# A change to a kernel

A Trainium2 kernel in raw Bass. Each change is traced through the code before it is run; then its result is given, and at the end why.

## The inputs

From the reference program:

~~~python
D_MODEL = 1024
BATCH = 1
SEQ = 512
DEPTH = 2
N_MEM = 256
N_MIXERS = 2
N_A = (DEPTH + 1) // 2
N_B = DEPTH // 2
MIX_WIDTH = D_MODEL
MEM_HEADS = 4
MEM_HEAD_DIM = MIX_WIDTH // 4 // MEM_HEADS
MEM_WIDTH = MEM_HEADS * MEM_HEAD_DIM
MIXER_WIDTH = MIX_WIDTH - MEM_WIDTH
GLA_HEADS = 4
GLA_DV = MIXER_WIDTH // GLA_HEADS
GLA_DK = GLA_DV // 2
GLA_HK = GLA_HEADS * GLA_DK
GLA_GATE_RANK = 16
GLA_GATE_TAU = 16.0
GLA_CHUNK = 64
GLA_IN = 2 * GLA_HK + MIXER_WIDTH + GLA_GATE_RANK + MEM_WIDTH + MIX_WIDTH
DIL_GROUPS = ((128, 1), (512, 4), (2048, 16))
DIL_HEADS = 6
DIL_HEAD_DIM = MIXER_WIDTH // DIL_HEADS
DIL_IN = len(DIL_GROUPS) * 3 * MIXER_WIDTH + MEM_WIDTH + MIX_WIDTH
ROPE_THETA = 500000.0
ROPE_DIM = DIL_HEAD_DIM // 4
NORM_EPS = 1e-6
CTX_LEN = 256
GRID_W = 64
HG_WIDTH = D_MODEL // 2
HG_DIM = 128
HG_HEADS = HG_WIDTH // HG_DIM
CHUNK = 64
DA_WIDTH = D_MODEL // 4
DA_HEADS = 4
DA_V = DA_WIDTH // DA_HEADS
DA_QK = DA_V // 2
Q_BLOCK = 128
FT_GROUPS = 4
def setup_inputs(seed=0):
    out = dict(first_inputs(seed))
    for name, value in second_inputs(seed + 1).items():
        if name != "x":
            out[name + "_2"] = value
    return out
def setup_inputs(seed=0):
    import zlib
    import numpy as np
    out = dict(_drawn_inputs(seed))
    spreads = {}
    factors = {'mem_norm_w': 8.0,
     'norm_w': 2.813,
     'b_gate': 2.694,
     'gla_norm_w': 5.505,
     'norm_g_2': 3.02,
     'hg_lb_logits_2': 8.0,
     'hg_onorm_2': 8.0,
     'da_subln_2': 8.0}
    for name, (base, spread) in spreads.items():
        noise = np.random.default_rng([zlib.crc32(name.encode()), seed]).standard_normal(out[name].shape)
        drawn = base * np.exp(spread * noise) if base else spread * noise
        out[name] = __import__('jax').numpy.asarray(drawn.astype(out[name].dtype))
    for name, factor in factors.items():
        out[name] = (out[name] * factor).astype(out[name].dtype)
    return out
~~~

## The kernel

This version passes the check below. Parts that the changes do not touch are left out, as marked.

~~~python
import math
import itertools
from collections import Counter
from contextlib import ExitStack
import numpy as np
import concourse.bass as bass
from concourse import mybir
F32 = mybir.dt.float32
F32R = mybir.dt.float32r
BF16 = mybir.dt.bfloat16
U16 = mybir.dt.uint16
U32 = mybir.dt.uint32
# ... lines 13 to 40 left out
        lo, hi = CW[name]
# ... lines 42 to 97 left out
        self.steps, self.count = [], Counter()
    def add(self, kind, *key):
        self.count[kind] += 1
        self.steps.append((kind, self.count[kind], key))
        return self.count[kind]
class Ring:
    def __init__(self, *aps):
        self.aps, self.until, self.busy, self.i = list(aps), [() for _ in aps], [False] * len(aps), 0
# ... lines 106 to 116 left out
        self.until[j], self.busy[j] = points, False
# ... lines 118 to 120 left out
    def wait_ge(self, name, value):
        if self.met.get(name, 0) < value:
            self.met[name] = value
            self.o.wait_ge(self.sems(name), value)
    def wait_all(self, points):
        for name, value in points:
            self.wait_ge(name, value)
# ... lines 128 to 131 left out
    def activation(self, out, in_, func, **kw):
        need = ACT_SET.get(func)
        if need is not None and need != self.loaded:
            self.o.preload_act_table_set(need)
            self.loaded = need
        return self.o.activation(out, in_, func, **kw)
# ... lines 138 to 151 left out
    for _ in range(start):
        next(follow, None)
    due = 0
    for _ in lead:
# ... lines 156 to 159 left out
    for _ in follow:
# ... lines 161 to 163 left out
    for _ in lead:
# ... lines 165 to 171 left out
        self.slot, self.view, self.ready, self.until, self.loads = slot, view, ready, until, loads
class Proj:
    def __init__(self, out, pairs, need, until, copies, free, beside=None):
        self.beside = beside
        self.out, self.pairs, self.need, self.until, self.copies, self.free = out, pairs, need, until, copies, free
# ... lines 177 to 181 left out
        self.banks, self.until, self.hn = (0, 1, 2, 3), (), None
# ... lines 183 to 185 left out
        self.pair, self.turn, self.out, self.need, self.vneed = pair, turn, out, [], []
        self.state, self.q_ready, self.steps, self.lv, self.am, self.slots = {}, {}, [], {}, {}, {}
        self.cum, self.kt, self.dec, self.begun, self.multiplied, self.ended, self.gneed = {}, {}, {}, False, False, False, None
def build(nc, A, out, dump=None):
    with ExitStack() as ctx:
        made = {}
        def sem(name):
            if name not in made:
                made[name] = ctx.enter_context(nc.semaphore("s_" + name))
            return made[name]
        PS = ctx.enter_context(nc.psum_tensor("PS", [128, 8, 512], F32))[:, :, :]
        top = [-(-nc.sbuf_base // 32) * 32]
        def at(name, offset, cols, dt=F32):
# ... lines 199 to 204 left out
        BMOD = sb("BMOD", 96)
        MOD = sb("MOD", 2 * 96)
# ... lines 207 to 210 left out
        XC = sb("XC", 2048)
# ... lines 212 to 214 left out
        WR = sb("WR", 2 * 4096)
# ... lines 216 to 218 left out
        AR_AT = top[0]
        ARN = (nc.sbuf_usable_end - AR_AT) // 4
        AR = at("AR", AR_AT, ARN)
        XSP = nc.dram_tensor("x_spill", (128, 6144), F32, kind="Internal").ap()
        class Arena:
            def __init__(self, base=AR, size=ARN, at=0):
                self.at, self.base, self.size = at, base, size
            def get(self, cols):
                assert self.at + cols <= self.size, (self.at, cols, self.size)
                self.at += cols
                return self.base[:, self.at - cols:self.at]
# ... lines 230 to 232 left out
        ident, ones, eps = con("ident"), con("ones"), con("eps")[:, 0:1]
# ... lines 234 to 257 left out
        bank = lambda b: PS[:, b, :]
# ... lines 259 to 262 left out
        P = Plan()
        wslots = {i: WR[:, 4096 * i:4096 * (i + 1)] for i in range(2)}
        wslots.update({f"q{i}": WR[:, 1024 * i:4096] for i in range(4)})
        wuntil, wloads, wturn = {i: () for i in wslots}, Counter(), [0]
# ... lines 267 to 273 left out
        def fence():
            return P.add("fence")
        def load(src, kt, n, slot=None):
            if slot is None:
                slot = wturn[0] % 2
# ... lines 279 to 286 left out
        def load_flat(ap, cols):
            slot = wturn[0] % 2
# ... lines 289 to 293 left out
        def proj(out_, pairs, chunk, need, until, copies, free=(), beside=None, hold=False):
# ... lines 295 to 304 left out
        def count_copies(p):
            for eng, *_ in p.copies:
                count = copies_a if eng == "a" else copies_d
# ... lines 308 to 318 left out
        def tok(act_k, i, chunk, c0, n, ring, need, dst, eng, scale=None, free=(), K=8):
# ... lines 320 to 324 left out
        def feat(act_k, lo, hi, chunk, c0, m, ring, need, dst, eng, scale=None, free=(), K=8):
# ... lines 326 to 357 left out
        P.add("setup")
        ar = Arena()
        KV = ar.get(2 * 1024)
        first_base = ar.at
# ... lines 362 to 370 left out
        def mem_job(m, PB, PT, sring, tring, oring):
# ... lines 372 to 379 left out
            n = P.add("ma_x", m)
# ... lines 381 to 386 left out
            n = P.add("ma_t", m)
            tring.done(j, ("ma_c", n))
            PB.done(jp, ("ma_t", n))
# ... lines 390 to 396 left out
            n = P.add("ma_f", m)
            oring.done(j, ("ma_f", n))
# ... lines 399 to 402 left out
        def project_out(BRv, nb, tiles, gain, extra, W, copies, finish, need=None, r=None, between=None, free=()):
            def turned(i):
                points = []
                for a in range(0, nb, 4):
# ... lines 407 to 413 left out
                    t.n = P.add("turn", t)
                    turn_counts[t.eng] += 1
                    t.done = ("turn_" + t.eng, turn_counts[t.eng])
# ... lines 417 to 420 left out
            got = turned(tiles[0])
            for i in tiles:
                points, got = got, turned(i + 1) if i + 1 in tiles else None
                ps, bs = [], []
                for c, w in enumerate(W):
                    b = 4 + (2 * i + c) % 4
                    steps = proj(bank(b), [(src(k)[:, 128 * i:128 * i + 128], w.view[:, k, :]) for k in range(8)], w, points,
                                 out_until.get(b, ()), copies(i, c, bank(b)), free)
# ... lines 429 to 436 left out
        turn_counts, out_until = Counter(), {}
        def add_x(i, c, bk):
            o = X3[:, i, 512 * c:512 * c + 512]
            return [("d", o, bk, "add")]
        def out_weights(wout):
            return [load(wout[:, 512 * c:512 * c + 512], 8, 512) for c in range(2)]
# ... lines 443 to 451 stand in the diff
                c = len(chunks)
                if c < count:
# ... lines 454 to 490 stand in the diff
        P.add("ld", "gcon", WGU[0:16, :], A["w_gate_up"].rearrange("o a n -> (o a) n"), 0, ())
        P.add("ld", "gcon", R64, A["k_gla"][:, 0:512].bitcast(F32), 0, ())
        P.add("ld", "gcon", CAUSAL, A["k_gla"][:, 512:576], 0, ())
        wa = A["w_in_a"][0]
        split_slot()
        kvs = [[(A["w_memkv"][l][:, lo:lo + 256], 256) for lo in (0, 256)] for l in range(2)]
# ... lines 497 to 500 left out
        def fetch():
            if len(fetched) < len(some):
                ap, n = some[len(fetched)]
                fetched.append(load(ap, 8, n, ("q0", "q2")[len(fetched) % 2]))
# ... lines 505 to 510 left out
        mods = modulation(0, MODH, 7, [1] * 12)
# ... lines 512 to 521 left out
        def steps_of(out_, pairs, w, need, dst, eng, scale=None, free=(), halves=True):
            j, bk, until = fring.take()
            o = out_(bk)
            for p in proj(o, pairs, w, need, until, [(eng, dst, o, scale)], free):
                if halves:
# ... lines 527 to 529 left out
            if not halves:
# ... lines 531 to 534 left out
        def memkv(l, need, between=lambda: None):
            n = len(got)
            w = piece()
            for f in range(2):
                yield from steps_of(lambda bk: bk[:, 0:256], [(w.view[:, k, 128 * f:128 * f + 128], hk(k)[:, 512:768]) for k in range(8)], w, need,
                                    kT[l][:, f, :], eng_of(f), halves=False)
                between()
            w = piece()
            for i in range(2):
                yield from steps_of(lambda bk: bk[:, 0:256], [(hk(k)[:, 512 + 128 * i:640 + 128 * i], w.view[:, k, :]) for k in range(8)], w, need,
                                    vM[l][:, i, :], eng_of(i), halves=False)
# ... lines 546 to 552 left out
        def features(w, c0, m, dst, eng, scale=None):
            yield from steps_of(lambda bk: bk[0:m, 0:512], [(w.view[:, k, c0:c0 + m], hk(k)[:, 0:512]) for k in range(8)], w, ths[5], dst, eng, scale)
        def tokens(dst, eng, free=()):
            w = piece()
            for i in range(4):
                yield from steps_of(lambda bk: bk[:, 0:256], [(hk(k)[:, 128 * i:128 * i + 128], w.view[:, k, :]) for k in range(8)], w, ths[5],
                                    dst(i), eng(i), None, free, halves=False)
        def projections():
            yield from memkv(0, ths[1], next_norm)
            next_norm()
            P.add("setup2")
            yield from features(piece(), 0, 16, GL[0:16, :], "d")
            ready = got[-1:]
            for h in range(4):
                j, bk, until = fring.take()
                n = P.add("gl", h, bk[0:96, :], until, ready)
# ... lines 569 to 650 left out
        for _ in with_some(with_some(projections(), lanes, LANES), mods, 1.4, 5):
            pass
        for _ in with_some(lanes, mods, 1):
            pass
        for _ in mods:
# ... lines 656 to 663 left out
        ar = Arena(at=first_base)
# ... lines 665 to 669 left out
        for _ in range(2):
# ... lines 671 to 694 left out
        def parts_load(p, until=()):
            if p < len(SEQ):
                n = sum(w for _, w, _ in SEQ[p])
                slot = p % 2 if p else "first"
# ... lines 699 to 721 left out
        def three(w, of, c0, n, lo, hi, features=False):
# ... lines 723 to 744 left out
        def rec_bufs(K, V, nt, nd, mask, early, late, products, weights, decays):
            TT = 128 * nt
            def own(get):
                return dict(SP=[Ring(get(nt * V)) for _ in range(nd)], QH=[Ring(get(TT)) for _ in range(nd)], DEC=[Ring(decays.pop()) for _ in range(nd)])
            both = dict(KH=Ring(early(TT)), KT=[Ring(early(K * nt)) for _ in range(nd)], mask_need=mask)
# ... lines 750 to 754 left out
        def prepare(H, before=None):
# ... lines 756 to 910 left out
        for slot in range(2):
# ... lines 912 to 917 left out
        oring.until[0] = out_until[7]
# ... lines 919 to 942 left out
        def gate_job(ring):
            for at_ in range(19, 22):
                w, c0 = parts[at_], 384 * (at_ - 19)
# ... lines 946 to 1060 left out
        for _ in itertools.chain(mems, gates):
# ... lines 1062 to 1143 left out
        for l in range(2):
            both = l == 0
# ... lines 1146 to 1148 left out
            ar = Arena()
# ... lines 1150 to 1221 left out
            for b_ in range(2):
                def get(n, b_=b_):
                    if b_:
                        return X[:, 768 * n:768 * n + 768] if n < 5 else XC[:, 768 * (n - 5):768 * (n - 4)]
                    return EX[:, 768 * n:768 * n + 768] if n < 5 else ar.get(768)
# ... lines 1227 to 1231 left out
            set_until = [(), (("spill", spilled[0]),), ()]
            early, beside = Arena(at=early_at), Arena(at=ar.at, size=early_at)
# ... lines 1234 to 1253 left out
            def project(h, prr=prr, slots=None, after=None, both=both, l=l, sets=sets, heads=heads, th=th, set_until=set_until):
# ... lines 1255 to 1285 left out
                def one(n, lo, hi, last, o, got):
# ... lines 1287 to 1297 left out
                    if slots and last:
                        weights(n + 2)
                late_copies = slots is not None
# ... lines 1301 to 1311 left out
                ng = P.count["hg"]
                if slots is None:
                    w = load([(128 * j, 128, a) for j, a in enumerate(pieces(h)[3:])], 8, 256)
                    ws += [Chunk(w.slot, w.view[:, :, 128 * j:128 * j + 128], w.ready, w.until, ()) for j in range(2)]
                yield
                for i in range(6):
# ... lines 1318 to 1320 left out
                    if i == 4:
                        for d in range(2):
                            P.add("hl", LG[d], ng - 1 + d)
                        H.need += [("hl", P.count["hl"]), ("hg_k", ng), ("hq", nq)] + ([] if both else [("qzero", P.count["qzero"])])
# ... lines 1325 to 1332 left out
                    if i < nt and slots is None:
                        p = proj_now(bk[:, 0:256], [(hk(k)[:, 128 * i:128 * i + 128], w.view[:, k, :]) for k in range(8)], v, th, until, [cv, cg], free,
                                     hold=late_copies)
                    elif i < nt:
                        p = proj_now(bk[:, 0:128], x(v) + x(g), v, [g.ready, *th], until, [cv, cg], free, bk[:, 128:256], hold=late_copies)
                        wuntil[g.slot] = wuntil[v.slot]
# ... lines 1339 to 1343 left out
                if h == 2:
                    early_w[h + 1] = load(pieces(h + 1)[0], 8, 128, slots(h + 1)[0])
# ... lines 1346 to 1348 left out
                H.gneed = ("hv", P.count["hv"])
            def main(h, heads=heads, set_until=set_until):
                def ended():
                    heads[h].ended = True
                    set_until[h % 3] = (("hoe", P.count["hoe"]), ("ho", P.count["ho"]), ("hl_p", heads[h].weighed), ("hl_q", heads[h].weighed))
                yield from recur(heads[h], ended)
            by_quarter = lambda h: [quarters[(5 * h + j) % 2] for j in range(5)]
            def third_set(set_until=set_until):
                split_slot()
                set_until[2] = wuntil[1]
# ... lines 1359 to 1366 left out
            attention_stage(l, [4, 5, 0, 1, 2, 3] if both else [0, 1, 2, 3], QKT, DV, BR, PAs, PTds, SQ, fill)
            for _ in filling:
                pass
            fence()
            for d in range(2):
                P.add("ld", "mask", hb[0]["mask"][d].bitcast(U16), A["k_mask"][:, 512 * d:512 * d + 512], P.count["fence"], ())
            levels_first(heads[0])
            preps = [prepare(heads[h + 1], heads[h]) for h in range(3)] + [iter(())]
            early_w[2] = load(pieces(2)[0], 8, 128, by_quarter(2)[0])
            flow = itertools.chain(*[project(h, prr=hturn, slots=by_quarter, after=heads[0] if h == 3 else None) for h in (2, 3)])
            spare = ["q0"]
            def freed(heads=heads, spare=spare):
# ... lines 1379 to 1385 stand in the diff
            for _ in mods:
                pass
            join_slot()
            wuntil[1] = set_until[2]
            W = out_weights(A["w_out_2"][l])
            fence()
            n = P.count["fence"]
            P.add("ld", "spill", X, XSP[:, 0:4096], n, (("spill", spilled[0]),))
            spilled[0] += 16
            if both:
                P.add("ld", "spill", XC, XSP[:, 4096:6144], n, ())
                spilled[0] += 16
            xneed = [("spill", spilled[0])]
            TT = 128 * nt
            LO_AT, WC_AT, AC_AT = AR_AT + 4 * 6144, AR_AT + 4 * 12288, AR_AT + 4 * 18432
            HH = [at(f"HI{l}", HT_AT, 6144, F32R).rearrange("p (k n) -> p k n", k=8)[:, :, 0:TT], k3(at(f"LO{l}", LO_AT, 8 * TT, F32R), 8)]
            WC = at(f"WC{l}", WC_AT, 3 * 2048, F32R)
            AC = at(f"AC{l}", AC_AT, 8 * TT, F32R)
            assert 18432 + 8 * TT <= ARN
            Yf = AR[:, 0:nt * 1024].rearrange("p (i n) -> p i n", i=nt)
            SQs, TMs, DGs = ([AR[:, 18432 + 1024 * j + 512 * c:18944 + 1024 * j + 512 * c] for c in range(2)] for j in range(3))
            hn = [HNB, AR[:, 21504:22528]]
            tmps = [AR[:, 22528 + 512 * c:23040 + 512 * c] for c in range(2)]
# ... lines 1409 to 1418 left out
            def after_y(i, ps, bs, GV=GV, rows=rows, xneed=xneed, SQs=SQs, TMs=TMs, items=items, hn=hn, tmps=tmps, HH=HH, cols=cols, cneed=cneed, l=l):
                next(rows, None)
                gneed = [("rr_a", rr_counts["a"]), ("rr_d", rr_counts["d"])]
                n = P.add("rs", [bank(b) for b in bs], [p.n for p in ps], SQs, TMs, xt(i), GV[:, 0 if i < 4 else 1, :], [*gneed, *xneed])
# ... lines 1423 to 1439 left out
            fspans = [(0, 512), (512, 768)] if both else [(0, 512)]
# ... lines 1441 to 1446 left out
            def convert(kind, b, c):
# ... lines 1448 to 1453 left out
                if c == (3 if kind == "up" else 1):
                    wuntil[w.slot] = (("cv_d", n),)
# ... lines 1456 to 1464 left out
            drn = banks(6, 7) if both else banks(4, 5, 6, 7)
            ufree = {b_: [*tr.until[b_], *(("norm_m", 2 * items[-1].n),)] if b_ < 2 else [("norm_m", 2 * items[-1].n)] if b_ < 4 else list(out_until[b_]) for b_ in range(6)}
            for b_, j in zip((6, 7) if both else (4, 5, 6, 7), range(4)):
# ... lines 1468 to 1508 left out
            for kind, b, c in sched:
# ... lines 1510 to 1531 left out
                elif c == 0:
                    for _ in gating:
                        pass
                    halves = [conv.pop((kind, b, c_)) for c_ in range(2)]
# ... lines 1536 to 1538 left out
                    def ending(halves=halves, b=b, ja=ja, ac=ac, an=an, done={}, nu=tuple(x for b_ in (2, 3) for x in ufree[b_]), both=both, nt=nt, down=down,
                               Yf=Yf, GF=GF, fneed=fneed, yat=yat, JUNK=JUNK, hn1=hn1, cols=cols, cneed=cneed, ths=ths):
                        for i in range(nt + 3):
                            if i < nt:
                                for c_, (j, o, ready) in enumerate(halves):
                                    down(i, c_, b, o, ready, ac, an)
                            if 1 <= i <= nt:
                                done[i - 1] = add_normed(Yf[:, i - 1, :], i - 1, GF, [*fneed, ("dn_d", yat[i - 1, 0]), ("dn_d", yat[i - 1, 1])], JUNK)
                                if not both:
                                    P.add("store", i - 1, done[i - 1])
                            if both and 2 <= i <= nt + 1:
# ... lines 1550 to 1553 left out
                            if both and i >= 3:
# ... lines 1555 to 1559 left out
                    if not both:
                        for _ in follow:
                            pass
                    if both:
# ... lines 1564 to 1567 left out
        def pe_program(e):
            mm = lambda o, l, r, start, stop: e.o.matmul(o, l, r, start=start, stop=stop, skip_group_check=True)
            def turn(bk, ins):
                for i, a in enumerate(ins):
                    m = e.o.transpose(bk[0:a.shape[1], 128 * i:128 * i + a.shape[0]], a, ident[0:a.shape[0], 0:a.shape[0]])
                return m
# ... lines 1574 to 1577 left out
            def setup(n):
                e.wait_ge("const", CONST_N)
                turn(bank(0), [VR[0:VTOT, :], BR_[0:96, :], GR[0:4, 0:96], GR[0:5, 128:256]]).then_inc(sem("set_pe"))
            def fence(n):
                e.o.drain().then_inc(sem("fence"))
                e.wait_ge("fence", 4 * n)
            def norm2(n, v):
                for hf in range(2):
# ... lines 1586 to 1590 left out
                    turn(bank(v.banks[(u - 1) % len(v.banks)]), [hn[:, 128 * (4 * hf + k):128 * (4 * hf + k + 1)] for k in range(4)]).then_inc(sem("norm_t"))
            def pj0(n, p):
                e.wait_all(p.need)
                e.wait_all(p.until)
                half = len(p.pairs) // 2
                for k in range(half):
                    mm(p.out, *p.pairs[k], k == 0, False)
            def pj1(n, p):
                half = len(p.pairs) // 2
                out, first = (p.out, 0) if p.beside is None else (p.beside, half)
                for k in range(half, len(p.pairs)):
# ... lines 1602 to 1607 left out
            def ma_t(n, m):
                e.wait_ge("ma_e", n)
                e.wait_all(m.tb_until)
                turn(m.tb, [m.p[:, 128 * j:128 * j + 128] for j in range(2)]).then_inc(sem("ma_t"))
            def ma_o(n, m):
                e.wait_ge("ma_c", n)
                e.wait_all(m.ob_until)
                group(m.ob[:, 0:64], [(m.t[:, 128 * j:128 * j + 128], m.v[j]) for j in range(2)]).then_inc(sem("ma_o"))
            def turn_(n, t):
# ... lines 1617 to 1636 stand in the diff
                e.wait_ge("gcon", 48)
                mm(bk, WGU[0:16, 96 * h:96 * h + 96], GL[0:16, :], True, True).then_inc(sem("gl_p"))
            def hp3(n, H, d, a, b, kh, kt, bk, until, kt_until, ready):
                e.wait_ge(*ready)
                e.wait_all(until)
                turn(bk, [kh[0:H.K, 128 * i:128 * i + 128] for i in range(a, b)]).then_inc(sem("hp_t"))
            def hp4(n, H, some, bk, until):
# ... lines 1644 to 1667 left out
            def ho(n, H, i, bk, until):
# ... lines 1669 to 1676 left out
                for t in range(2):
                    for d in range(len(H.dirs)):
                        if i + t in H.state[d]["at"]:
                            e.wait_ge(*H.state[d]["at"][i + t])
# ... lines 1681 to 1687 left out
            def g3(n, g, bk, until):
                e.wait_ge("g_o", n)
                e.wait_all(until)
                turn(bk, [g.lg[:, 128 * i:128 * i + 128] for i in range(4)]).then_inc(sem("g_t"))
# ... lines 1692 to 1700 left out
            def g5(n, g, to, until, u):
                e.wait_ge(*g.turned)
# ... lines 1703 to 1708 left out
            def g6(n, g, i, bk, until):
                o = lambda t, lo: bk[lo:lo + 64, 192 * t:192 * t + 192]
                e.wait_ge(*g.masked)
                e.wait_ge(*g.at[3 if i == 0 else 6])
# ... lines 1713 to 1722 left out
            def qturn(n, ins, tb, until, ready, to, eng, free):
                e.wait_ge(*ready)
                e.wait_all(until)
                turn(tb, ins).then_inc(sem("qturn_p"))
# ... lines 1727 to 1732 left out
            def da_t(n, a, x, lo, hi, tb, until, eng):
                e.wait_ge("da_e", x)
                e.wait_all(until)
                turn(tb, [a.p[:, 128 * j:128 * j + 128] for j in range(lo, hi)]).then_inc(sem("da_t"))
# ... lines 1737 to 1744 left out
            def df_s(n, a):
                e.wait_ge("df_e", 2 * (n - 1))
                for lo, hi in a.spans:
                    b = 0 if lo == a.spans[0][0] else 1
                    for m_ in range(2):
                        m = e.o.matmul(bank(2 * m_ + b)[:, 0:hi - lo], a.q[m_], a.k[m_][:, lo:hi], start=True, stop=True)
                m.then_inc(sem("df_s"))
            def df_t(n, a):
# ... lines 1753 to 1755 left out
                for lo in range(0, a.nk, 4):
                    m = turn(bank(4 + lo // 4), [a.p[:, 128 * j:128 * j + 128] for j in range(lo, min(a.nk, lo + 4))])
                m.then_inc(sem("df_t"))
            def df_o(n, a):
                e.wait_ge("df_c", n)
                group(bank(5)[:, 256:320], [(a.t[:, 128 * j:128 * j + 128], a.v[j]) for j in range(a.nk)]).then_inc(sem("df_o"))
# ... lines 1762 to 1783 left out
            return dict(setup=setup, fence=fence, norm2=norm2, pj0=pj0, pj1=pj1, ma_s=ma_s, ma_t=ma_t, ma_o=ma_o, turn=turn_, mod_m=mod_m, mod_t=mod_t,
                        gl=gl, hp3=hp3, hp4=hp4, hl3=hl3, ho=ho, g3=g3, g4=g4, g5=g5, g6=g6, qturn=qturn, da_s=da_s, da_t=da_t, da_o=da_o, rr=rr, df_s=df_s,
                        df_t=df_t, df_o=df_o, up=up, dn=dn, dump=dumped(e))
        def act_program(e):
            def rstd(st, n, count, name, v):
                e.wait_ge(name, v)
                e.activation(st[:, n:2 * n], st[:, 0:n], ACT.Ln, scale=1.0 / count, bias=eps).then_inc(sem(name))
                e.wait_ge(name, v + 1)
                e.activation(st[:, n:2 * n], st[:, n:2 * n], ACT.Exp, scale=-0.5).then_inc(sem(name))
            def setup(n):
                e.wait_ge("const", CONST_N)
            def setup2(n):
# ... lines 1796 to 1804 left out
            def fence(n):
                e.o.drain().then_inc(sem("fence"))
                e.wait_ge("fence", 4 * n)
            def norm1(n, v):
# ... lines 1809 to 1814 left out
            def norm2(n, v):
                if v.split:
                    for hf in range(2):
# ... lines 1818 to 1823 left out
                        e.activation(hi, k3(v.tmps[hf]), ACT.Copy).then_inc(sem("norm_h"))
            def pj1(n, p):
                if not p.hold:
                    pjc(n, p)
            def pjc(n, p):
                for eng, to, bk, scale in p.copies:
                    if eng == "a":
                        e.wait_ge("pj", p.n)
                        e.wait_all(p.free)
                        e.activation(to, bk, ACT.Copy, scale=1.0 if scale is None else scale).then_inc(sem("pj_a"))
            def ma_x(n, m):
                st = stat(4, 8, n)
# ... lines 1836 to 1841 stand in the diff
                if t.eng == "a":
                    e.wait_ge("turn_p", n)
                    for j, (to, bk, scale) in enumerate(t.copies):
                        c = e.activation(to, bk, ACT.Copy, scale=1.0 if scale is None else scale)
                    c.then_inc(sem("turn_a"))
            def gl(n, h, bk, until, ready):
                z, m = LGA[0:96, h, :], TMP[0:96, :]
# ... lines 1849 to 1855 left out
            def hp1(n, H, d, kh, kh_until, dec, dec_until, qh, qh_until):
# ... lines 1857 to 1866 left out
            def hp3(n, H, d, a, b, kh, kt, bk, until, kt_until, ready):
                K = H.K
# ... lines 1869 to 1872 left out
                e.activation(o, i3, ACT.Copy).then_inc(sem("hp_v"))
# ... lines 1874 to 1892 left out
            def g3(n, g, bk, until):
                e.wait_ge("g_t", n)
                o = g.KT.rearrange("p (i n) -> p i n", i=4)
                e.activation(o, bk.rearrange("p (i n) -> p i n", i=4)[:, :, 0:96], ACT.Copy).then_inc(sem("g_v"))
# ... lines 1897 to 1904 left out
            def qturn(n, ins, tb, until, ready, to, eng, free):
                if eng == "a":
# ... lines 1907 to 1909 left out
                    e.activation(to, tb[:, 0:128 * w].rearrange("p (g n) -> p g n", g=w), ACT.Copy).then_inc(sem("qturn_a"))
# ... lines 1911 to 1915 left out
            def da_t(n, a, x, lo, hi, tb, until, eng):
                if eng == "a":
                    e.wait_ge("da_t", n)
                    e.wait_all(a.t_until)
                    e.activation(a.t[:, 128 * lo:128 * hi], tb[:, 0:128 * (hi - lo)], ACT.Copy).then_inc(sem("da_ca"))
# ... lines 1921 to 1925 left out
            def rr(n, gv, dg, g, bk, until, eng):
                if eng == "a":
                    e.wait_ge("rr_p", n)
                    e.activation(gv, bk, ACT.Copy).then_inc(sem("rr_a"))
# ... lines 1930 to 1950 left out
            def df_t(n, a):
                e.wait_ge("df_t", n)
                e.wait_ge("df_o", n - 2)
                for lo in range(0, a.nk, 4):
                    hi = min(a.nk, lo + 4)
                    m = e.activation(a.t[:, 128 * lo:128 * hi], bank(4 + lo // 4)[:, 0:128 * (hi - lo)], ACT.Copy)
# ... lines 1957 to 1973 left out
            def cvh(n, hi, src, ready, until):
                e.wait_ge(*ready)
                e.wait_all(until)
                e.activation(hi, src, ACT.Copy).then_inc(sem("cv_a"))
            def gt(n, v, pg, pu, up_n, until, late, a_until):
                e.wait_ge("up", up_n)
                e.wait_all(until)
                e.activation(v, pg, ACT.Silu).then_inc(sem("gt_s"))
                if late:
                    gt_end(n, late, a_until)
            def gt_end(n, late, a_until):
                hi, lo, v, m, _ = late
# ... lines 1986 to 1992 stand in the diff
            tt, ts, stt, copy = e.o.tensor_tensor, e.o.tensor_scalar, e.o.scalar_tensor_tensor, e.o.tensor_copy
            def setup(n):
                e.wait_ge("set_pe", 1)
                bk = bank(0)
                copy(VEC[:, 0:VTOT], bk[:, 0:VTOT]).then_inc(sem("set_d"))
                copy(BMOD, bk[:, 128:224]).then_inc(sem("set_d"))
                copy(MISC[0:96, 0:4], bk[0:96, 256:260]).then_inc(sem("set_d"))
                copy(MISC[:, 4:9], bk[:, 384:389]).then_inc(sem("set_d"))
                e.wait_ge("set_d", 4)
            def setup2(n):
                for l in range(2):
                    ts(MISC[:, 7 + l:8 + l], MISC[:, 7 + l:8 + l], 1.0 - LIN[l], None, ALU.mult).then_inc(sem("set_d"))
                e.wait_ge("more", 16 * len(MORE_LOADS))
# ... lines 2006 to 2037 left out
            def fence(n):
                e.o.drain().then_inc(sem("fence"))
                e.wait_ge("fence", 4 * n)
            def norm1(n, v):
# ... lines 2042 to 2044 left out
            def norm2(n, v):
                for hf in range(2):
# ... lines 2047 to 2049 left out
                    gb = v.g[:, ks].unsqueeze(2).broadcast_to([128, 4, 128])
# ... lines 2051 to 2054 left out
                    tt(to, k3(bank(v.banks[(u - 1) % len(v.banks)])), gb, ALU.mult).then_inc(sem("norm_m"))
                    if v.b is not None:
                        bb = v.b[:, ks].unsqueeze(2).broadcast_to([128, 4, 128])
                        e.wait_ge("norm_m", u)
                        tt(to, to, bb, ALU.add).then_inc(sem("norm_b"))
# ... lines 2060 to 2065 left out
            def pj1(n, p):
                if not p.hold:
                    pjc(n, p)
            def pjc(n, p):
                for eng, to, bk, scale in p.copies:
                    if eng == "d":
# ... lines 2072 to 2075 left out
                        elif scale is None:
                            c = copy(to, bk)
# ... lines 2078 to 2080 left out
            def ma_x(n, m):
                st = stat(4, 8, n)
                e.wait_ge("ma_s", n)
                e.wait_ge("ma_f", n - 8)
# ... lines 2085 to 2087 left out
            def ma_t(n, m):
# ... lines 2089 to 2091 left out
                e.wait_ge("ma_t", n)
                e.wait_all(m.t_until)
                copy(m.t[:, 0:256], m.tb[:, 0:256]).then_inc(sem("ma_c"))
            def ma_f(n, m):
# ... lines 2096 to 2098 left out
                ts(m.o, m.ob[:, 0:64], st[:, 3:4], None, ALU.mult).then_inc(sem("ma_f"))
            def ga(n, b, g):
                e.wait_ge("ga_a", n)
                tt(b, b, g, ALU.mult).then_inc(sem("ga_d"))
            def turn_(n, t):
                if t.eng == "d":
                    e.wait_ge("turn_p", n)
# ... lines 2106 to 2130 stand in the diff
                ts(z, bk, NBG[:, h:h + 1], None, ALU.add).then_inc(sem("gl_z"))
                e.wait_ge("gl_a", 3 * n)
                ts(z, z, 0.0, 1.0 / 16.0, ALU.min, ALU.mult).then_inc(sem("gl_m"))
                e.wait_ge("gl_m", n)
                stt(z, m, -1.0 / 16.0, z, ALU.mult, ALU.add).then_inc(sem("gl_l"))
            def hp1(n, H, d, kh, kh_until, dec, dec_until, qh, qh_until):
                k, lg, rev, order = H.dirs[d]
# ... lines 2138 to 2145 left out
                tt(kh.rearrange("p (i n) -> p i n", n=128), end.broadcast_to([K, nt, 128]), b3, ALU.subtract).then_inc(sem("hp_s"))
# ... lines 2147 to 2149 left out
            def hp5(n, H, a, d, r, g):
# ... lines 2151 to 2153 left out
                if a == 0:
                    e.wait_all(H.state[d]["until"])
                    copy(s3[:, nx, :], r).then_inc(sem("hp_u"))
                else:
                    e.wait_ge(*H.state[d]["at"][i])
                    e.wait_ge("hp_d", DEC_N[id(H), d])
                    stt(s3[:, nx, :], s3[:, i, :], H.dec[d][0:H.K, i:i + 1], r, ALU.mult, ALU.add).then_inc(sem("hp_u"))
            def hl1(n, H, i, d, xb, until):
                k, lg, rev, order = H.dirs[d]
                K = H.K
# ... lines 2164 to 2167 left out
                for l in range(7):
                    h = 64 >> l
                    v = lambda a: a.rearrange("p (n t h) -> p n t h", t=2, h=h)
                    b4 = v(lg[:, lo:hi])
                    ref = b4[:, :, 1, 0:1] if rev else b4[:, :, 0, h - 1:h]
                    s = tt(v(x3[:, l, :])[:, :, 0 if rev else 1, :], b4[:, :, 0 if rev else 1, :], ref.broadcast_to([K, 128 // h, h]), ALU.subtract)
# ... lines 2174 to 2182 left out
            def hl4(n, H, d, L, M, m_until, Am, a_until):
                rev = H.dirs[d][2]
                mk = H.b["mask"][rev].bitcast(BF16).unsqueeze(1).broadcast_to([128, 2, 512])
# ... lines 2186 to 2188 left out
                tt(M.rearrange("p (t n) -> p t n", t=2), L["S"], mk, ALU.mult).then_inc(sem("hl_z"))
# ... lines 2190 to 2204 left out
            def g1(n, g):
                e.wait_ge("gcon", 48)
                e.wait_all(g.lneed)
                e.o.tensor_tensor_scan(g.lg, R64[0:96, :], g.lg, 0.0, ALU.mult, ALU.add).then_inc(sem("g_c"))
            def g2(n, g):
# ... lines 2210 to 2214 left out
                tt(c8(g.lg), c8(g.k), c8(g.E)[:, :, 63:64].broadcast_to([96, 8, 64]), ALU.mult).then_inc(sem("g_o"))
            def g4(n, g, bk, until):
# ... lines 2217 to 2219 left out
                e.o.copy_predicated(g.A, CAUSAL.unsqueeze(1).broadcast_to([128, 4, 64]), bk[:, 0:256].rearrange("p (i n) -> p i n", i=4)).then_inc(sem("g_a"))
            def g5(n, g, to, until, u):
                e.wait_ge("g_p", n)
                c0 = min(to)
                if c0:
                    e.wait_ge(*g.at[c0 - 1])
                for c, r in to.items():
                    if c == 0:
                        copy(g.SP[:, 1, :], r).then_inc(sem("g_u"))
                    else:
                        e.wait_ge("g_u", u + c - c0)
# ... lines 2231 to 2256 left out
            def qturn(n, ins, tb, until, ready, to, eng, free):
                if eng == "d":
# ... lines 2259 to 2261 left out
                    copy(to, tb[:, 0:128 * w].rearrange("p (g n) -> p g n", g=w)).then_inc(sem("qturn_d"))
            def da_x(n, a):
# ... lines 2264 to 2268 left out
                for gg in range(3):
                    c0, wd = 128 * offs[gg], 128 * a.ns[gg]
                    stt(a.p[:, c0:c0 + wd], sall[:, gg, 0:wd], 128.0 ** -0.5, DM[:, ends[gg] - wd:ends[gg]], ALU.mult, ALU.add).then_inc(sem("da_k"))
# ... lines 2272 to 2276 left out
            def da_t(n, a, x, lo, hi, tb, until, eng):
# ... lines 2278 to 2281 left out
                if eng == "d":
                    e.wait_ge("da_t", n)
                    e.wait_all(a.t_until)
                    copy(a.t[:, 128 * lo:128 * hi], tb[:, 0:128 * (hi - lo)]).then_inc(sem("da_cd"))
# ... lines 2286 to 2296 left out
            def rg(n, cl, dg, c):
                e.wait_ge("rr_c", c)
                e.wait_ge("rr_p", n - 2)
                tt(k3(dg), ident.unsqueeze(1).broadcast_to([128, 4, 128]), cl.unsqueeze(2).broadcast_to([128, 4, 128]), ALU.mult).then_inc(sem("rr_g"))
            def rr(n, gv, dg, g, bk, until, eng):
                if eng == "d":
                    e.wait_ge("rr_p", n)
                    copy(gv, bk).then_inc(sem("rr_d"))
# ... lines 2305 to 2341 left out
            def df_o(n, a):
                e.wait_ge("df_o", n)
                copy(a.o, bank(5)[:, 256:320]).then_inc(sem("df_y"))
# ... lines 2345 to 2350 left out
            def df_f(n, a):
                e.wait_ge("df_q", 4 * n)
                v = a.rows.rearrange("p (h n) -> p h n", h=4)
                tt(v, v, stat(44, 8, n)[:, 4:8].unsqueeze(2).broadcast_to([128, 4, 64]), ALU.mult)
# ... lines 2355 to 2373 left out
                hi, lo, v, m, _ = late
                e.wait_ge("gt_h", m)
                tt(lo, v, hi.bitcast(F32), ALU.subtract).then_inc(sem("gt_l"))
            def dn(n, o, ac, tk, bk, need, y, first, before):
                e.wait_ge("dn", n)
                if first:
                    copy(y, bk).then_inc(sem("dn_d"))
# ... lines 2381 to 2387 stand in the diff
        def pool_program(e):
            tt = e.o.tensor_tensor
            def fence(n):
                e.o.drain().then_inc(sem("fence"))
                e.wait_ge("fence", 4 * n)
            def hp2(n, H, d, kh, qh):
                e.wait_ge("hp_x", n)
                tt(qh, H.q, qh, ALU.mult).then_inc(sem("hp_p"))
            def hl1(n, H, i, d, xb, until):
                k, lg, rev, order = H.dirs[d]
                K = H.K
# ... lines 2399 to 2402 left out
                for l in range(7):
                    h = 64 >> l
                    v = lambda a: a.rearrange("p (n t h) -> p n t h", t=2, h=h)
                    b4 = v(lg[:, lo:hi])
                    ref = b4[:, :, 1, 0:1] if rev else b4[:, :, 0, h - 1:h]
                    s = tt(v(x3[:, l, :])[:, :, 1 if rev else 0, :], ref.broadcast_to([K, 128 // h, h]), b4[:, :, 1 if rev else 0, :], ALU.subtract)
# ... lines 2409 to 2424 left out
            return dict(fence=fence, hp2=hp2, hl1=hl1, hl2=hl2, g2=g2, an=an, dump=dumped(e))
        def sp_program(e):
            def setup(n):
# ... lines 2428 to 2430 left out
            def inputs(n):
                for i in range(2):
                    e.o.dma_start(X3[:, 2 * i:2 * i + 2, :], A["x"][:, 256 * i:256 * i + 256, :].rearrange("o (i p) n -> p (o i) n", p=128)).then_inc(sem(f"x{i}"), 16)
                for to, src in MORE_LOADS:
                    e.o.dma_start(to, src).then_inc(sem("more"), 16)
# ... lines 2436 to 2439 left out
            def ld(n, name, to, src, fences, need):
                e.wait_ge("fence", 4 * fences)
                e.wait_all(need)
                e.o.dma_start(to, src).then_inc(sem(name), 16)
            def dump_(n, to, src, fences):
                e.wait_ge("fence", 4 * fences)
# ... lines 2446 to 2449 left out
            def stored(n):
                e.wait_ge("out", 64)
                e.wait_ge("dump", 16 * P.count["dump"])
            return dict(setup=setup, inputs=inputs, load=load, ld=ld, dump=dump_, store=store, stored=stored)
# ... lines 2454 to 2479 left out
        for engine, wrap, program in ((nc.tensor, Queue, pe_program), (nc.scalar, ActQueue, act_program),
                                      (nc.vector, Queue, dve_program), (nc.gpsimd, Queue, pool_program), (nc.sync, Queue, sp_program)):
# ... lines 2482 to 2506 left out
~~~

## The check

Each version is built for the chip and then run in the instruction-level simulator with its race detector on. The run must end, and the outputs must be finite and agree with the reference within bounds. A version can fail by a data race, a semaphore race, a deadlock, NaN or inf, wrong values, a read of memory that it has not written, or a refusal by the build. The simulator fills memory that was never written with NaN and refuses most reads of bytes that still belong to an earlier tile. The race detector takes semaphore waits and drains, with what follows from them, as order. Queue order serves between TensorE's matmuls and transposes, except in the row-tile case below; on another engine it does not order a compute instruction's write after an earlier compute instruction's read, whatever the distance. It also counts as data races, when nothing orders them, two engines on one PSUM bank and 32-partition quadrant, reads included; two matmuls from different row tiles of one tiling mode into one bank and quadrant; and two Pool instructions in which different Q7 cores both read or both write the same 16 partitions, the cores being counted from each operand's start partition. A wait on an engine's compute instruction covers its earlier compute instructions. Most reads of SBUF or PSUM bytes last written under another tensor's name are refused, padding included.

## Change 1, to the kernel above

~~~diff
--- before.py
+++ after.py
@@ -443,9 +443,8 @@
         def gates_applied(BRv, G):
             ns = [P.add("ga", BRv[:, i, :], G[:, i, :]) for i in range(4)]
             return {i: ("ga_d", n) for i, n in enumerate(ns)}
-        def modulation(l, half, b, slots, ahead=0, until=(), width=512, more=lambda: None):
-            bk = bank(b)[:, 0:128]
-            P.add("mod_0", bk, until)
+        def modulation(l, halves, b, slots, width=512, more=lambda: None):
+            P.add("mod_0", bank(b))
             count = 6144 // width
             chunks = []
             def chunk(slot=None):
@@ -454,37 +453,34 @@
                     chunks.append(load(A["w_mod_2"][l][:, width * c:width * c + width], 8, width, slot or slots[c]))
             chunk()
             yield
-            for c in range(count):
-                w = chunks[c]
-                n = P.add("mod_m", w, bk, P.count["mod_0"], width)
-                wuntil[w.slot] = (("mod_m", n),)
-                if c >= ahead:
+            for c0 in range(0, count, 4):
+                for q in range(4):
+                    w = chunks[c0 + q]
+                    n = P.add("mod_m", w, bank(b)[:, 128 * q:128 * q + 128], P.count["mod_0"], P.count["mod_d"], width)
+                    wuntil[w.slot] = (("mod_m", n),)
                     chunk(w.slot if width == 256 else None)
                     extra = more()
                     if extra:
                         chunk(extra)
+                    for _ in range(7 if width == 256 else 4):
+                        yield
+                P.add("mod_h", halves, bank(b), n)
+                yield
+                P.add("mod_t", halves, bank(b))
                 yield
                 if width == 256:
                     yield
-                P.add("mod_h", half, bk)
-                yield
-                P.add("mod_t", half, bank(b)[:, 128:256])
-                yield
-                if width == 256:
+                P.add("mod_d", l, c0, bank(b), width)
+                yield
+                if width == 512:
                     yield
-                    yield
-                P.add("mod_d", l, c, bank(b)[:, 128:256], width)
-                yield
-                if c < ahead:
-                    chunk()
-                yield
         ar = Arena(at=first_base)
         BR1 = ar.get(4096).rearrange("p (i n) -> p i n", i=4)
         QM1 = ar.get(1024).rearrange("p (f n) -> p f n", f=2)
         qkf = ar.get(8 * 512).rearrange("p (f n) -> p f n", f=8)
         VG = ar.get(4 * 768).rearrange("p (i n) -> p i n", i=4)
         LGA = ar.get(4 * 512).rearrange("p (f n) -> p f n", f=4)
-        R64, CAUSAL, MODH = ar.get(512), ar.get(64).bitcast(U32), ar.get(128)
+        R64, CAUSAL, MODH = ar.get(512), ar.get(64).bitcast(U32), [ar.get(512)]
         PBs, PTs = [ar.get(256) for _ in range(4)], [ar.get(256) for _ in range(4)]
         gbufs = [dict(E=ar.get(512), KT=ar.get(384), SP=ar.get(8 * 192), A=ar.get(256)) for _ in range(2)]
         GL, WGU, TMP = XC[:, 0:512], XC[:, 512:896], XC[:, 1024:1536]
@@ -1379,7 +1375,7 @@
                 if heads[3].gneed and spare:
                     wuntil["q0"] = (*wuntil["q0"], *wuntil["q1"])
                     return spare.pop()
-            mods = modulation(1, XC[:, 1536:1664], 7, ["q2"] * 24, 0, width=256, more=freed) if both else iter(())
+            mods = modulation(1, [XC[:, 1536:1664], WR[:, 7936:8192], AR[:, early.at:early.at + 128]], 7, ["q2"] * 24, width=256, more=freed) if both else iter(())
             for h in range(4):
                 together(with_some(with_some(main(h), mods, MODS[h]), flow, FLOW[l]), preps[h], RATE[l][h], 1)
             carried_end()
@@ -1617,20 +1613,20 @@
                 e.wait_all(t.need)
                 e.wait_all(t.until)
                 turn(t.bk, t.ins).then_inc(sem("turn_p"))
-            def mod_m(n, w, bk, zero, width):
+            def mod_m(n, w, bk, zero, turned, width):
                 e.wait_ge(*w.ready)
                 e.wait_ge("mod_0", zero)
                 e.wait_ge("cond", 2)
-                e.wait_ge("mod_d", n - 1)
+                e.wait_ge("mod_d", turned)
                 ks = width // 64
                 for k in range(ks):
                     for j in range(4):
                         kj, c0 = (k, 128 * j) if width == 512 else (k + 4 * (j // 2), 128 * (j % 2))
                         m = mm(bk[32 * j:32 * j + 2, :], CV[:, kj, :], w.view[:, kj, c0:c0 + 128], k == 0, k == ks - 1)
                 m.then_inc(sem("mod_m"))
-            def mod_t(n, half, t):
+            def mod_t(n, halves, t):
                 e.wait_ge("mod_h", n)
-                e.o.transpose(t, half, ident).then_inc(sem("mod_t"))
+                turn(t, [h[:, lo:lo + 128] for h in halves for lo in range(0, h.shape[1], 128)]).then_inc(sem("mod_t"))
             def gl(n, h, bk, until, ready):
                 e.wait_all(until)
                 e.wait_all(ready)
@@ -1836,6 +1832,14 @@
                 e.wait_ge("ma_m", n)
                 e.wait_all(m.p_until)
                 e.activation(m.p[:, 0:256], m.s[:, 0:256], ACT.Exp, bias=st[:, 1:2], scale=0.125, accum_out=st[:, 2:3]).then_inc(sem("ma_e"))
+            def mod_h(n, halves, bk, m):
+                e.wait_ge("mod_m", m)
+                e.wait_ge("mod_t", n - 1)
+                lo = 0
+                for h in halves:
+                    a = e.activation(h, bk[:, lo:lo + h.shape[1]], ACT.Copy)
+                    lo += h.shape[1]
+                a.then_inc(sem("mod_h"))
             def ga(n, b, g):
                 e.activation(g, g, ACT.Silu).then_inc(sem("ga_a"))
             def turn_(n, t):
@@ -1986,7 +1990,7 @@
                 e.wait_ge("gt_m", m)
                 e.wait_all(a_until)
                 e.activation(hi, v, ACT.Copy).then_inc(sem("gt_h"))
-            return dict(setup=setup, setup2=setup2, fence=fence, norm1=norm1, norm2=norm2, pj1=pj1, pjc=pjc, ma_x=ma_x, ga=ga, turn=turn_, gl=gl, hp1=hp1, hp3=hp3,
+            return dict(setup=setup, setup2=setup2, fence=fence, norm1=norm1, norm2=norm2, pj1=pj1, pjc=pjc, ma_x=ma_x, mod_h=mod_h, ga=ga, turn=turn_, gl=gl, hp1=hp1, hp3=hp3,
                         hl1=hl1, ho=ho, g1=g1, g3=g3, g6=g6, qturn=qturn, da_x=da_x, da_t=da_t, fnorm=fnorm, rr=rr, an=an, rs=rs, df_x=df_x, df_t=df_t, df_q=df_q,
                         hg=hg, hq=hq, hl=hl, hv=hv, cvh=cvh, gt=gt, gt_end=gt_end, dump=dumped(e))
         def dve_program(e):
@@ -2106,25 +2110,21 @@
                     for to, bk, scale in t.copies:
                         c = copy(to, bk) if scale is None else ts(to, bk, scale, None, ALU.mult)
                     c.then_inc(sem("turn_d"))
-            def mod_0(n, bk, until):
-                e.wait_all(until)
+            def mod_0(n, bk):
                 e.o.memset(bk, 0.0).then_inc(sem("mod_0"))
-            def mod_h(n, half, bk):
-                e.wait_ge("mod_m", n)
-                e.wait_ge("mod_t", n - 1)
-                copy(half, bk).then_inc(sem("mod_h"))
             def mod_d(n, l, c, t, width):
                 w = width // 128
-                o = MOD[:, 96 * l + 2 * w * c:96 * l + 2 * w * c + 2 * w].rearrange("p (j c) -> p j c", c=2)
-                bb = BMOD[:, 48 * l + w * c:48 * l + w * c + w].unsqueeze(2).broadcast_to([128, w, 2])
-                t4 = t.rearrange("p (j e) -> p j e", j=4)[:, :, 0:2]
+                o = MOD[:, 96 * l + 2 * w * c:96 * l + 2 * w * (c + 4)].rearrange("p (j c) -> p j c", c=2)
+                bb = BMOD[:, 48 * l + w * c:48 * l + w * (c + 4)].unsqueeze(2).broadcast_to([128, 4 * w, 2])
                 e.wait_ge("mod_t", n)
                 if width == 256:
-                    tt(o, t4[:, 0:2], bb, ALU.add).then_inc(sem("mod_e"))
-                    e.wait_ge("mod_e", c + 1)
-                    tt(o, t4[:, 2:4], o, ALU.add).then_inc(sem("mod_d"))
+                    t5 = t.rearrange("p (q h j e) -> p q h j e", q=4, h=2, j=2)[:, :, :, :, 0:2]
+                    o4, b4 = (a.rearrange("p (q j) c -> p q j c", q=4) for a in (o, bb))
+                    tt(o4, t5[:, :, 0], b4, ALU.add).then_inc(sem("mod_e"))
+                    e.wait_ge("mod_e", c // 4 + 1)
+                    tt(o4, t5[:, :, 1], o4, ALU.add).then_inc(sem("mod_d"))
                 else:
-                    tt(o, t4, bb, ALU.add).then_inc(sem("mod_d"))
+                    tt(o, t.rearrange("p (j e) -> p j e", j=16)[:, :, 0:2], bb, ALU.add).then_inc(sem("mod_d"))
             def gl(n, h, bk, until, ready):
                 z, m = LGA[0:96, h, :], TMP[0:96, :]
                 e.wait_ge("gl_p", n)
@@ -2381,7 +2381,7 @@
                 else:
                     e.wait_ge("dn_d", before)
                     tt(y, y, bk, ALU.add).then_inc(sem("dn_d"))
-            return dict(setup=setup, setup2=setup2, fence=fence, norm1=norm1, norm2=norm2, pj1=pj1, pjc=pjc, ma_x=ma_x, ma_t=ma_t, ma_f=ma_f, ga=ga, turn=turn_, mod_0=mod_0, mod_h=mod_h, mod_d=mod_d,
+            return dict(setup=setup, setup2=setup2, fence=fence, norm1=norm1, norm2=norm2, pj1=pj1, pjc=pjc, ma_x=ma_x, ma_t=ma_t, ma_f=ma_f, ga=ga, turn=turn_, mod_0=mod_0, mod_d=mod_d,
                         gl=gl, hp1=hp1, hp2=hp2, hp5=hp5, hl1=hl1, hl2=hl2, hl4=hl4, hoe=hoe, gz=gz, g1=g1, g2=g2, g4=g4, g5=g5, g7=g7, rope_d=rope_d, rope_a=rope_a, qturn=qturn,
                         da_x=da_x, da_t=da_t, da_o=da_o, fnorm=fnorm, rr_c=rr_c, rg=rg, rr=rr, cols=cols, an=an, rs=rs, df_x=df_x, df_w=df_w, df_o=df_o, df_q=df_q,
                         df_f=df_f, qzero=qzero, hg2=hg2, cvl=cvl, gt=gt, gt_end=gt_end, dn=dn, dump=dumped(e))
~~~

### Trace

1. Hunks in order, no judgement.
   - Generator `modulation`: `half` becomes the list `halves`, and `until` and `ahead` go. `mod_0` clears all 512 columns of `bank(b)`. Four `mod_m` share one `mod_h`, `mod_t` and `mod_d`.
   - Allocation: `MODH` grows from 128 to 512 columns.
   - Layer-1 call: halves are `XC[:, 1536:1664]`, `WR[:, 7936:8192]` and `AR[:, early.at:early.at + 128]`.
   - PE: `mod_m` waits on `turned`; `mod_t` makes four transposes over the matmul bank.
   - ACT: gains `mod_h`, in its dict too.
   - DVE: loses `mod_h`; `mod_0` loses its wait; `mod_d` handles four chunks.

2. Counts for width 512. `count` is 12, so groups start at c0 = 0, 4, 8. First group: `turned` = 0, `mod_m` runs 1 to 4, and `mod_h` 1 waits for `mod_m` 4. Second group: `turned` = 1, `mod_m` 5 to 8, `mod_h` 2 waits for 8. Last: `turned` = 2, `mod_h` 3 waits for 12. Width 256 has 24 chunks, hence six groups. Its first `mod_m` is 13 with `turned` = 3, and its last `mod_m` is 36, with `mod_h`, `mod_t` and `mod_d` 9. Each kind increments once per planned step, because `turn(...)` and the ACT loop put the increment on their last instruction. No deadlock appears: the fourth chunk of a group needs only its load, whose slot is freed by the previous `mod_m`.

3. Could `chunks[c0 + q]` be missing? One chunk is loaded before the loop and each `mod_m` is followed by another, capped by `count`. At c0 + q = 23 the list has 24 entries. An extra q0 load only advances it. The list is long enough.

4. Bank 7. Does the next group's transpose need zero rows? After the first `mod_t`, all rows hold transposed finite data. The next matmuls rewrite only rows 32j and 32j+1, and the other rows become unused columns after transposition. `mod_d` takes `[..., 0:2]` of each 32, so it selects exactly the rewritten rows. Starting chunk q = 1 clears written-bits over the bank and quadrant but leaves data, as the Trainium skill's PSUM page says. Chunk q = 0 has finished accumulating by then, so this is harmless.

5. Bank ordering. PE `mod_m` → ACT `mod_h` by `wait_ge("mod_m", m)`; ACT → PE by `wait_ge("mod_h", n)`; PE → DVE by `mod_t`; DVE → next PE by `wait_ge("mod_d", turned)`. Within a group PE alone writes. Both ACT and DVE may read PSUM. No bank collision arises in this chain. The removed `until` was its default `()` in both printed calls, so removing its wait loses nothing.

6. `mod_d` shapes. At 512, w = 4: output is 32 columns as [128, 16, 2], and input is [128, 16, 2]. At c0 = 8 the output offset is 64, reaching 96. At 256, w = 2: output is 16 columns, seen as [128, 4, 2, 2]. `t5` splits 512 as 4·2·2·32, and index h picks the k half placed by `kj = k + 4 * (j // 2)`. For c0 = 20 the offset in a layer is 80, reaching 96. `mod_e` waits 1 to 6 match its six increments. Each `tensor_tensor` has one PSUM input. Values agree.

7. Halves. Widths 128 + 256 + 128 = 512, giving four transpose inputs in the order in which the ACT copies split the bank. Reuse is guarded by `wait_ge("mod_t", n - 1)`. Is `early.at + 128` inside `AR` and unused? The allocations from `early` are left out, so that remains open. Whether the `MODH` total fits cannot be settled either; growth is 1536 bytes per partition.

8. `WR[:, 7936:8192]` lies in slot 1, which is `WR[:, 4096:8192]`. A head set of five pieces of 768 columns would occupy 3840 columns, up to 7936, so this tail suits a third set. The code of `third_set` is partly missing, but `set_until[2] = wuntil[1]` and later `wuntil[1] = set_until[2]` tie set 2 to slot 1. The first ACT write comes after the printed `fence()` before `flow`, and later projections use quarters of slot 0. Entry into the tail looks guarded.

9. Who overwrites the tail afterwards? After the heads come `for _ in mods: pass`, `join_slot()`, `wuntil[1] = set_until[2]` and `W = out_weights(A["w_out_2"][l])`. The latter makes two loads of 8·512 = 4096 columns, alternating slots, so one covers all of slot 1, including 7936:8192. The `fence()` comes only after them. Does `set_until[2]` cover the last `mod_t`?

10. `ended()` assigns `set_until[h % 3]`, so index 2 is set by head 2 alone. It holds `hoe`, `ho`, `hl_p` and `hl_q` as counted when head 2 ends. The `ho` wait covers PE work queued before that point. A `mod_t` planned during `main(3)`, or in the draining `for _ in mods`, is later and is not covered. The other relation is through slot 0: q2's `until` is `mod_m` 36 at most. `mod_h` 9, which writes `WR`, and `mod_t` 9, which reads it, both follow `mod_m` 36. Waiting for 36 therefore does not order either one with the DMA.

11. Do the mods last beyond head 2? The old 256-wide pace was eight yields per chunk, 32 for four; the new pace is 4·7 + 4 = 32. The duration is unchanged. `freed` gives the spare slot only once `heads[3].gneed` exists, hence after head 3's projection, and the mods are expected to have chunks left then. `MODS[h]` is also used for h = 3, and a drain follows. The rates are left out, so the exact last step cannot be counted, but this structure points to head 3.

12. Was the gap harmless before? The old half was in `XC` only, whose later load `ld "spill"` carries the fence count `n`. The new `AR` piece and the `XC` piece keep that protection, since any later load over them comes after `fence()`. Only the `WR` piece is exposed, because `out_weights` is issued ahead of the fence. Here the weight DMA is ordered after the users of the `WR` piece only by SP's semaphore waits, and SP need not wait for ACT's copy or PE's transpose.

13. Weighing. Counts, shapes, PSUM accumulation and bank order close. The unseen arena room is a lesser risk. The leading fault is the out-projection weight DMA over `WR[:, 7936:8192]` with no wait on the final `mod_h`/`mod_t`. It depends on the mods running past head 2, which the spare-slot logic makes likely. The forecast is a data race on those SBUF bytes. If the mods end earlier, the `ho` wait closes it and the version would pass.

Verdict before the run: it fails with a data race (chance of passing: 36 in 100).

### Result

The version failed with a data race.

~~~text
RaceCondition: Single-core race (core 0)
WRITE(WR_58) without proper synchronization with prior op WRITE(WR_58) which is Activation instruction #835, but this WRITE is only synchronized with Activation instructions through #829. The current op is SDMA packets on HWDGE queue of SP (qSPDynamicHW) engines 0,1,2,3,4,5,6,7,8,9,10,11,12,13,14,15 (#176 on engine 0).
Prior Instruction I-16778 : ACT Activation out=[dt.float32@WR_58_set+7936:[[8192, 128], [1, 256]]] in=[dt.float32@PS_set+3712:[[4096, 128], [1, 256]], 0, 1, 0] func=ActivationFunctionType.Copy 
Current Instruction I-24943 :  SP DMACopy wait:S[s_hl_q]>=18 out=[dt.float32@WR_58_set+4096:[[8192, 128], [512, 8], [1, 512]]] in=[dt.float32@in_w_out_2_set+512:[[1024, 128], [131072, 8], [1, 512]]] queue=qSPDynamicHW mode=Copy oob_is_err=True cce_op=AluOpType.bypass single_packet=False ant_dge_precooked=True  update:S[s_w1]+=16
~~~

## Trying a fix

Step 10 found this fault. ACT #835 copies bank 7 columns 128 to 383 into `WR` at 7936; the `w_out_2` DMA, waiting on `s_hl_q` >= 18 from `set_until[2]`, covers ACT only through #829. `wuntil[1]` must add the last `mod_t`, which covers the copy and PE's read.

~~~diff
--- before.py
+++ after.py
@@ -1383,5 +1383,5 @@
                 pass
             join_slot()
-            wuntil[1] = set_until[2]
+            wuntil[1] = (*set_until[2], ("mod_t", P.count["mod_t"]))
             W = out_weights(A["w_out_2"][l])
             fence()
~~~

The load of slot 1 now waits for `mod_t` 9, and that step follows `mod_h` 9, so both the ACT writes and the PE reads of the tail are ordered before the DMA. Nine is the final count, so layer 1 repeats a met wait and no deadlock appears. The `XC` and `AR` pieces stay behind the later fence. The left-out `early` allocations could still hide an overlap, a modest risk. Chance of passing: 86 in 100.

The patched version passed the check.

The passing run confirms that the added wait closes the reported race and that no deadlock or second fault follows; the patched version was not run on a chip. It cures the fault and keeps the whole change. The only order it adds is the missing one: the refill of slot 1 can no longer start before the last `mod_t` completes. The body of `load`, which turns `wuntil[1]` into waits of the DMA, is left out; the wait on `s_hl_q` in the message fits `set_until[2]` passed on in that way. The printed lines show no second place that needs the same wait.

## Why change 1 failed

The deciding rule comes from the Trainium skill's page "DMA: Bandwidth & Descriptors": a DMA is ordered after other work by semaphore waits made before it is issued. Before the change the half lay in `XC`, whose reload carries the later fence's count. A chip is exposed too (not run): a late copy could overwrite loaded weights, or the transpose could read weights.

The trace in hindsight. Steps 9 and 10 decided it: the full slot-1 load, and a `set_until[2]` that stops at head 2. Step 12 rightly added that the `fence()` comes too late.

Step 11 counted the pace correctly. At width 256 the old loop yields 1 + 1 + 1 + 1 + 2 + 1 + 1 = 8 times per chunk, the last being the yield after `if c < ahead`, so 32 for four; the new one yields 4·7 + 4 = 32. Over 24 chunks both give 192.

Step 8 rested on the partly left-out `third_set`, and step 11 on left-out rates. The message settles that an ACT write of the tail lies beyond the DMA's waits. The arena room that step 7 left open built and ran in the patched version.

To carry over. When scratch is placed in the unused tail of a recycled weight slot, check that the next load or other write over those bytes is ordered after the scratch's last writer and reader, directly or through a chain of waits, and not only after the users of the rest of the slot.
